# A change to a kernel

A Trainium2 kernel in raw Bass. Each change is traced through the code before it is run; then its result is given, and at the end why.

## The inputs

From the reference program:

~~~python
D_MODEL = 1024
BATCH = 1
SEQ = 256
DEPTH = 2
DEC_BATCH = 8
DEC_SEQ = 8
PAST_LEN = 2048
PAGE_SIZE = 128
N_META = 16
GDN_HEADS = 4
GDN_DK = 128
GDN_DV = 128
GDN_QK_W = GDN_HEADS * GDN_DK
GDN_V_W = GDN_HEADS * GDN_DV
GDN_CONV = 4
GDN_CONV_CH = 2 * GDN_QK_W + GDN_V_W
CHUNK = 64
SC_CH = D_MODEL - GDN_V_W
SC_CONV = 3
D_FF = 2816
NORM_EPS = 1e-6
L2_EPS = 1e-6
OFF_Q = 0
OFF_K = OFF_Q + GDN_QK_W
OFF_V = OFF_K + GDN_QK_W
OFF_Z = OFF_V + GDN_V_W
OFF_BETA = OFF_Z + GDN_V_W
OFF_A = OFF_BETA + GDN_HEADS
OFF_B = OFF_A + GDN_HEADS
OFF_C = OFF_B + SC_CH
OFF_H = OFF_C + SC_CH
PROJ_W = OFF_H + SC_CH
kernel_name = "hymba_gdn_shortconv_macaron_step"
_drawn_inputs = setup_inputs
def setup_inputs(seed: int = 0) -> dict:
    key = jax.random.key(seed)
    ks = jax.random.split(key, 20)
    nrm = jax.random.normal
    dt = jnp.exp(jax.random.uniform(ks[9], (DEPTH, GDN_HEADS), minval=math.log(1e-3), maxval=math.log(1e-1)))
    return {
        "x_prompt": nrm(ks[0], (BATCH, SEQ, D_MODEL), jnp.float32),
        "x_sample": nrm(ks[1], (DEC_BATCH, DEC_SEQ, D_MODEL), jnp.float32),
        "state_gdn": 0.1 * nrm(ks[2], (DEPTH, DEC_BATCH, GDN_HEADS, GDN_DK, GDN_DV), jnp.float32),
        "cache_gdn_conv": nrm(ks[3], (DEPTH, DEC_BATCH, GDN_CONV - 1, GDN_CONV_CH), jnp.float32),
        "cache_sconv": nrm(ks[4], (DEPTH, DEC_BATCH, SC_CONV - 1, SC_CH), jnp.float32),
        "meta_tokens": nrm(ks[5], (N_META, D_MODEL), jnp.float32),
        "w_in": nrm(ks[6], (DEPTH, D_MODEL, PROJ_W), jnp.float32) * D_MODEL ** -0.5,
        "w_out": nrm(ks[7], (DEPTH, D_MODEL, D_MODEL), jnp.float32) * D_MODEL ** -0.5,
        "conv_gdn": nrm(ks[8], (DEPTH, GDN_CONV, GDN_CONV_CH), jnp.float32) * GDN_CONV ** -0.5,
        "conv_sc": nrm(ks[10], (DEPTH, SC_CONV, SC_CH), jnp.float32) * SC_CONV ** -0.5,
        "a_log": jnp.log(jax.random.uniform(ks[11], (DEPTH, GDN_HEADS), minval=1.0, maxval=16.0)),
        "dt_bias": dt + jnp.log(-jnp.expm1(-dt)),
        "gdn_norm": 1.0 + 0.01 * nrm(ks[12], (DEPTH, GDN_DV), jnp.float32),
        "norm_gains": 1.0 + 0.01 * nrm(ks[13], (DEPTH, 6, D_MODEL), jnp.float32),
        "ffn1_gate": nrm(ks[14], (DEPTH, D_MODEL, D_FF), jnp.float32) * D_MODEL ** -0.5,
        "ffn1_up": nrm(ks[15], (DEPTH, D_MODEL, D_FF), jnp.float32) * D_MODEL ** -0.5,
        "ffn1_down": nrm(ks[16], (DEPTH, D_FF, D_MODEL), jnp.float32) * D_FF ** -0.5,
        "ffn2_gate": nrm(ks[17], (DEPTH, D_MODEL, D_FF), jnp.float32) * D_MODEL ** -0.5,
        "ffn2_up": nrm(ks[18], (DEPTH, D_MODEL, D_FF), jnp.float32) * D_MODEL ** -0.5,
        "ffn2_down": nrm(ks[19], (DEPTH, D_FF, D_MODEL), jnp.float32) * D_FF ** -0.5,
    }
def setup_inputs(seed=0):
    import zlib
    import numpy as np
    out = dict(_drawn_inputs(seed))
    spreads = {}
    factors = {}
    for name, (base, spread) in spreads.items():
        noise = np.random.default_rng([zlib.crc32(name.encode()), seed]).standard_normal(out[name].shape)
        drawn = base * np.exp(spread * noise) if base else spread * noise
        out[name] = jnp.asarray(drawn.astype(out[name].dtype))
    for name, factor in factors.items():
        out[name] = (out[name] * factor).astype(out[name].dtype)
    return out
~~~

## The kernel

This version passes the check below. Parts that the changes do not touch are left out, as marked.

~~~python
import itertools
from contextlib import ExitStack
import numpy as np
import concourse.bass as bass
from concourse import mybir
F32 = mybir.dt.float32
F32R = mybir.dt.float32r
ALU = mybir.AluOpType
ACT = mybir.ActivationFunctionType
P = 128
DEPTH = 2
D_MODEL = 1024
KT = D_MODEL // P
HEADS = 4
N_PROMPT, N_META = 256, 16
SEQS, SEQ_T = 8, 8
N_SAMPLE = SEQS * SEQ_T
T = N_PROMPT + N_SAMPLE + N_META
TT = 3
TP = TT * P
C_TILE = 2
# ... lines 22 to 25 left out
QKV_T = 12
# ... lines 27 to 37 left out
AT_IN = N_UP + N_DOWN
AT_OUT = AT_IN + N_IN
# ... lines 40 to 45 stand in the diff
PR_DOWN = (N_UP, PR_UP[1] + N_UP)
PR_IN = N_UP + N_DOWN
PR_OUT = PR_IN + 2 * N_IN
# ... lines 49 to 64 stand in the diff
READS = 2 * HEADS
# ... lines 66 to 81 left out
def delta_stages():
    after = {("kst",): [(("vt", C_TILE), LAG)]}
    for n, t in enumerate(ORDER):
        levels = LEVELS[t]
        after["vt", t] = []
        after["unit", t] = []
# ... lines 88 to 105 stand in the diff
        after["o_inv", t] = [(("o_cols", t), LAG)]
        after["rob", t] = [(("o_inv", t), 1)]
# ... lines 108 to 114 stand in the diff
        after["val_lo", half] = [(("val_hi", half), 1)]
        after["val_twin", half] = [(("val_lo", half), 1)]
    pairs = [(h, half) for half in range(2) for h in range(HEADS)]
    for k, (h, half) in enumerate(pairs):
# ... lines 119 to 154 left out
    for i, at in conv_at.items():
# ... lines 156 to 168 left out
        at = (TILE_OF["z", n] + 1 - first) * PARTS
# ... lines 170 to 184 left out
    after = delta_stages()
    followers = {name: [] for name in after}
    for name, before in after.items():
# ... lines 188 to 197 left out
    at = {}
    def fill(now):
        chosen, products = [], 0
# ... lines 201 to 233 left out
    for step in mixer_steps():
        if step[0] in EVACUATED_BY and step != ("o", C_TILE):
# ... lines 236 to 241 left out
    def __init__(self, sem, per_layer=0, by=1):
        self.sem, self.per, self.by = sem, per_layer, by
    def at(self, n, layer=0):
        return (layer * self.per + n + 1) * self.by
class Chain:
    def __init__(self, engine, sem):
        self.engine, self.sem, self.n = engine, sem, 0
    def step(self, ins):
        ins.then_inc(self.sem, 1)
        self.n += 1
        self.engine.wait_ge(self.sem, self.n)
def decoder_trunk(nc, io):
    ctx = ExitStack()
    with ctx:
# ... lines 256 to 264 left out
        def sb(name, shape, dt=F32):
            return place(name, shape, dt, region(size(shape)))
        def stack(at, *specs):
            out = []
            for name, shape, dt in specs:
                out.append(place(name, shape, dt, at))
                at += (size(shape) + 31) // 32 * 32
            return out, at
# ... lines 273 to 285 left out
        EPSC = sb("EPSC", [P, 2])
        HIST_G = sb("HIST_G", [P, DEPTH, QKV_T, SEQS, G_HIST])
# ... lines 288 to 293 stand in the diff
        sq_at = region(3 * TP * 4)
        (SQX0, SQX1, ACCY), sq_end = stack(sq_at, ("SQX0", [P, TP], F32), ("SQX1", [P, TP], F32), ("ACCY", [P, TP], F32))
# ... lines 296 to 307 left out
        SEQ_EL = sb("SEQ_EL", [P, HEADS, SEQS + 1])
        SEQ_GB = sb("SEQ_GB", [P, HEADS, SEQS + 1])
# ... lines 310 to 316 stand in the diff
        (QKV, UEXT, ZS, BY, QKM), at = stack(
            at, ("QKV", [P, QKV_T, TP], F32), ("UEXT", [P, 4, S_LEN], F32), ("ZS", [P, HEADS, T], F32),
# ... lines 319 to 324 stand in the diff
        SQ8 = place("SQ8", [P, KT, T], F32, at - size([P, KT, T]))
# ... lines 326 to 329 left out
        (VS, CV0, CV1, RB2), at = stack(g_at, ("VS", [P, TT, HEADS, P], F32), ("CV0", [P, G_LEN], F32),
                                   ("CV1", [P, G_LEN], F32), ("RB2", [P, T], F32))
# ... lines 332 to 337 left out
        (DA, EGB, KST), at = stack(y_at, ("DA", [P, TT, HEADS, P], F32), ("EGB", [P, HEADS, P], F32),
                                   ("KST", [P, HEADS, P], F32))
# ... lines 340 to 342 left out
        KSP, VSP = [KSP0, KSP1], [VSP0, VSP1]
# ... lines 344 to 350 stand in the diff
        def sig(name, per, by=1):
            return Signal(ctx.enter_context(nc.semaphore(name)), per, by)
        def sem(name):
            return ctx.enter_context(nc.semaphore(name))
        in_x = [sem(f"in_x{m}") for m in range(KT)]
        in_par, in_masks, in_hist, in_gate = sem("in_par"), sem("in_masks"), sem("in_hist"), sem("in_gate")
# ... lines 357 to 359 left out
        raw_in = [[sig(f"raw_in{i}_{half}", 0, 16) for half in range(2)] for i in range(SLOTS)]
# ... lines 361 to 367 stand in the diff
        x_cols, x_root, x_inv, x_rows, x_rb = (sig(n, 3) for n in ("x_cols", "x_root", "x_inv", "x_rows", "x_rb"))
# ... lines 369 to 373 left out
        tap0, conv_done = sig("tap0", QKV_T + 4), sig("conv_done", QKV_T)
# ... lines 375 to 380 left out
        new_hist, qk_hist = sig("new_hist", 2), sig("qk_hist", 1)
        key_norm, seq_copied = sig("key_norm", 1), sig("seq_copied", 1)
        small = sig("small", 1 + TT)
        to_act, to_dve = sig("to_act", 3 + TT), sig("to_dve", 1 + TT)
# ... lines 385 to 391 stand in the diff
        seq_spread = sig("seq_spread", 2 * HEADS)
        key_hi, key_lo, key_twin = sig("key_hi", 2), sig("key_lo", 2), sig("key_twin", 2)
        val_hi, val_lo, val_twin = sig("val_hi", 2), sig("val_lo", 2), sig("val_twin", 2)
        o_inv, o_full = sig("o_inv", TT), sig("o_full", TT)
# ... lines 396 to 398 left out
        def mask(name, width=P):
            return MK[:, MASKS.index(name), 0:width]
        def heads_of(ap):
            return ap.unsqueeze(1).to_broadcast([P, HEADS, P])
# ... lines 403 to 408 left out
        def bank(i):
# ... lines 410 to 425 stand in the diff
        GCOL = CUM[:, 24:36].rearrange("p (t h) -> p t h", t=TT)
# ... lines 427 to 431 left out
        Y_ROWS, X_ROWS = PS[:, 7, 0:TP], PS[:, 6, 0:TP]
# ... lines 433 to 452 left out
        STEPS = mixer_steps()
# ... lines 454 to 456 left out
        NTH = {step: sum(other[0] == step[0] for other in STEPS[:n]) for n, step in enumerate(STEPS)}
        SEQ_NAMES = [name for name in GROUP_ORDER if name[0] == "sn"]
        SEQ_BUF = [SB0, SB1]
        def quad(n):
            return slice(n * QUAD, (n + 1) * QUAD)
# ... lines 462 to 468 stand in the diff
            chunks = [n % CHUNKS for n in range(slot_of(layer, c), layer * CHUNKS + c, SLOTS)]
# ... lines 470 to 484 left out
        def hidden(buf, c, n):
# ... lines 486 to 492 stand in the diff
                    if at <= c < at + N_UP:
# ... lines 494 to 498 left out
            def load_half(layer, c, half):
                slot, cols = slot_of(layer, c), piece(c, half)
                sp.dma_start(RAW[slot][:, cols], source(layer, c)[:, cols]).then_inc(raw_in[slot][half].sem, 16)
# ... lines 502 to 508 stand in the diff
                sp.dma_start(X[:, m, :], io["x"][:, m, :]).then_inc(in_x[m], 16)
            sp.dma_start(PAR_ALL[:, :, :], io["par"]).then_inc(in_par, 16)
# ... lines 511 to 518 left out
            sp.dma_start(MK[:, 0:2, :], io["masks"][:, 0:2, :]).then_inc(in_ones, 16)
            load(0, 2)
            for layer in range(DEPTH):
                for c in range(CHUNKS):
# ... lines 523 to 528 stand in the diff
                        sp.dma_start(HIST_G[:, :, :, :, :], io["hist_g"]).then_inc(in_hist, 16)
                        sp.dma_start(HIST_S[:, :, :, :, :], io["hist_s"]).then_inc(in_hist, 16)
                        sp.dma_start(GATE_P[:, :, :, :], io["gate_p"].partition_broadcast(P)).then_inc(in_gate, 16)
                    if c == 4 and layer > 0:
                        sp.wait_ge(w8_lo.sem, w8_lo.at(0, layer - 1))
                        sp.dma_start(W8R[:, :], io["w_8"][layer]).then_inc(w8_in.sem, 16)
                    if c == 8:
                        if layer > 0:
                            sp.wait_ge(states_out.sem, states_out.at(1, layer - 1))
                        sp.dma_start(SEQ_S[:, :, :, :], io["states"][layer]).then_inc(states_in.sem, 16)
                    if (layer, c) >= (0, SLOTS):
                        load(layer, c)
            for g in range(KT // 2):
                sp.wait_ge(y_done.sem, y_done.at(g))
# ... lines 543 to 549 stand in the diff
            for buf in (*SQX, *SQY, ACCX):
# ... lines 551 to 553 left out
            for layer in range(DEPTH):
# ... lines 555 to 567 left out
                for step in STEPS:
                    what, t = step[0], step[-1]
                    if what == "evac" and TILES[t][0] == "qkv":
                        n = TILES[t][1]
                        pool.wait_ge(proj_read.sem, proj_read.at(t, layer))
                        pool.tensor_copy(NEW_G[:, n, 0, :], EXT[:, n, G_SEQ0 - G_HIST:G_SEQ0])
# ... lines 574 to 579 stand in the diff
                            pool.dma_start(io["new_g"][layer], NEW_G[:, :, :, :]).then_inc(hist_out.sem, 16)
                    elif what == "evac" and TILES[t][0] == "h":
# ... lines 582 to 585 left out
                        if n == 3:
                            ins.then_inc(new_hist.sem, 1)
                            pool.wait_ge(new_hist.sem, new_hist.at(1, layer))
                            pool.dma_start(io["new_s"][layer], NEW_S[:, :, :, :]).then_inc(hist_out.sem, 16)
                pool.wait_ge(evac["dve"].sem, evac["dve"].at(LEFT_PSUM["st", 1][1], layer))
                pool.dma_start(io["state_p"][layer], PR_S[:, :, :]).then_inc(states_out.sem, 16)
                pool.wait_ge(evac["dve"].sem, evac["dve"].at(LEFT_PSUM[SEQ_NAMES[-1]][1], layer))
# ... lines 593 to 599 stand in the diff
                if layer == DEPTH:
                    return
                slot, cols = slot_of(layer, c), piece(c, half)
                act.wait_ge(*landed(layer, c, half))
                act.activation(WH[slot][:, cols], RAW[slot][:, cols], ACT.Copy).then_inc(split_hi.sem, 1)
# ... lines 605 to 705 left out
            def evacuated(ins):
                ins.then_inc(evac["act"].sem, 1)
            def group(name, layer):
                act.wait_ge(filled.sem, filled.at(GROUP_INDEX[name], layer))
                return heads_bank(name)
# ... lines 711 to 715 left out
            def mixer(layer):
                act.preload_act_table(ACT.Exp)
                for step in STEPS:
# ... lines 719 to 751 left out
                    elif what == "gb":
                        act.wait_ge(dd_raw.sem, dd_raw.at(NTH[step], layer))
                        act.activation(DA[:, t, :, :], DA[:, t, :, :], ACT.Exp).then_inc(dd_exp.sem, 1)
                        evacuated(act.activation(QKM[:, t, :, :], heads_bank(step), ACT.Exp))
                    elif what == "vt":
                        act.wait_ge(key_norm.sem, key_norm.at(0, layer))
# ... lines 758 to 768 stand in the diff
                        for q in sorted(KEY_HI[t], key=lambda q: q != t):
                            ins = act.activation(KSP[t][quad(q), :, :], KTL[quad(t), C_TILE, :, :], ACT.Copy)
                        ins.then_inc(key_hi.sem, 1)
                    elif what == "key_twin":
                        act.wait_ge(key_lo.sem, key_lo.at(NTH["key_lo", t], layer))
                        one, two = KEY_LO[t]
# ... lines 775 to 782 left out
                        act.wait_ge(val_lo.sem, val_lo.at(NTH["val_lo", t], layer))
# ... lines 784 to 837 left out
            for layer in range(DEPTH):
                ffn(layer, 0)
                act.wait_ge(w8_in.sem, w8_in.at(0, layer))
                if layer > 0:
                    act.wait_ge(small.sem, small.at(0, layer - 1))
                act.activation(W8X[:, :, 0:2 * HEADS], W8R[:, :].rearrange("p (k c) -> p k c", k=KT),
                               ACT.Copy).then_inc(w8_hi.sem, 1)
                boundary(layer, 0)
                mixer(layer)
                boundary(layer, 1)
# ... lines 848 to 854 stand in the diff
                if layer == DEPTH:
                    return
                slot, cols = slot_of(layer, c), piece(c, half)
                dve.wait_ge(split_hi.sem, split_hi.at(PIECE[c] + half, layer))
                dve.tensor_tensor(WL[slot][:, cols], RAW[slot][:, cols], WH[slot][:, cols].bitcast(F32),
                                  ALU.subtract).then_inc(split_lo.sem, 1)
# ... lines 861 to 1002 left out
            def group(name, layer):
                dve.wait_ge(filled.sem, filled.at(GROUP_INDEX[name], layer))
                return heads_bank(name)
            def evacuated(ins):
                ins.then_inc(evac["dve"].sem, 1)
# ... lines 1008 to 1011 left out
            def mixer(layer):
                for step in STEPS:
# ... lines 1014 to 1078 left out
                    elif what == "unit":
# ... lines 1080 to 1119 stand in the diff
                        ks = group(step, layer)
# ... lines 1121 to 1138 left out
                        dve.wait_ge(key_hi.sem, key_hi.at(NTH["key_hi", t], layer))
# ... lines 1140 to 1142 left out
                        dve.wait_ge(val_hi.sem, val_hi.at(NTH["val_hi", t], layer))
# ... lines 1144 to 1150 left out
                        dve.wait_ge(val_twin.sem, val_twin.at(NTH["val_twin", half], layer))
# ... lines 1152 to 1225 left out
            for layer in range(DEPTH):
                ffn(layer, 0)
                dve.wait_ge(w8_hi.sem, w8_hi.at(0, layer))
                dve.tensor_tensor(W8X[:, :, 2 * HEADS:], W8R[:, :].rearrange("p (k c) -> p k c", k=KT),
                                  W8X[:, :, 0:2 * HEADS].bitcast(F32), ALU.subtract).then_inc(w8_lo.sem, 1)
                boundary(layer, 0)
                mixer(layer)
                boundary(layer, 1)
# ... lines 1234 to 1240 stand in the diff
                pe.matmul(out, wh, xl, start=False, stop=False)
# ... lines 1242 to 1245 left out
            def split(layer, c, half):
                pe.wait_ge(split_lo.sem, split_lo.at(PIECE[c] + half, layer))
# ... lines 1248 to 1308 left out
            def ffn(layer, s):
# ... lines 1310 to 1328 left out
                def down_tile(m):
                    for half in range(2):
# ... lines 1331 to 1335 left out
                        for q in range(DH):
                            f = half * DH + q
                            if m == 0:
# ... lines 1339 to 1347 stand in the diff
                    pe.matmul(Y_COLS[:, t:t + 1], ACCY[:, tcols(t)], mask("ones", 1), start=(t == 0), stop=False)
                pe.wait_ge(y_sq.sem, y_sq.at(j * KT + KT - 1, layer))
                for t in range(TT):
# ... lines 1351 to 1358 stand in the diff
            def bank_free(name, layer):
                index = GROUP_INDEX[name]
                if index >= 3:
                    evacuated(GROUP_ORDER[index - 3], layer)
                if index == 2:
                    pe.wait_ge(proj_read.sem, proj_read.at(4, layer))
            def per_head_products(name, layer, lhsT, rhs, transpose=False):
                bank_free(name, layer)
                out = heads_bank(name)
                for h in range(HEADS):
                    if transpose:
                        ins = pe.transpose(out[:, h, :], lhsT(h), mask("ident"))
                    else:
                        ins = pe.matmul(out[:, h, :], lhsT(h), rhs(h), start=True, stop=True)
                ins.then_inc(filled.sem, 1)
# ... lines 1374 to 1377 left out
            def mixer(layer):
# ... lines 1379 to 1385 stand in the diff
                        entry(layer, 1, AT_IN, T, True)
                    elif what == "part":
                        _, i, part = step
# ... lines 1389 to 1445 left out
                    elif what == "x":
                        _, t, m = step
                        if m == 2:
# ... lines 1449 to 1477 stand in the diff
                        h, half = t // 2, t % 2
                        if t == 0:
                            pe.wait_ge(states_in.sem, states_in.at(0, layer))
                            pe.wait_ge(proj_read.sem, proj_read.at(3, layer))
                            pe.wait_ge(q_decayed.sem, q_decayed.at(ORDER.index(C_TILE), layer))
                        for s in range(half * SEQS // 2, (half + 1) * SEQS // 2):
                            own = slice(s * SEQ_T, (s + 1) * SEQ_T)
                            cols = slice(N_PROMPT + s * SEQ_T, N_PROMPT + (s + 1) * SEQ_T)
# ... lines 1486 to 1504 left out
                    elif what == "ks":
                        evacuated(("st", ORDER[ORDER.index(t) - 1]), layer)
# ... lines 1507 to 1514 stand in the diff
                        part = slice(META_AT, META_AT + N_META) if t == C_TILE else slice(0, P)
                        per_head_products(step, layer, lambda h: KTL[part, t, h, :], lambda h: NVP[part, t, h, :])
                    elif what == "o" and t != C_TILE:
                        evacuated(("nv", t), layer)
                        pe.wait_ge(q_decayed.sem, q_decayed.at(ORDER.index(t), layer))
# ... lines 1520 to 1526 left out
                    elif what == "sn":
                        _, h, half = step
                        pe.wait_ge(key_twin.sem, key_twin.at(NTH["key_twin", half], layer))
# ... lines 1530 to 1544 left out
                        pe.wait_ge(o_inv.sem, o_inv.at(NTH["o_inv", t], layer))
# ... lines 1546 to 1580 left out
def constants():
    at = np.arange(P)
    chunk = np.where(at < N_SAMPLE, at // SEQ_T, np.where(at < META_AT + N_META, SEQS, SEQS + 1))
    row, col = at[:, None], at[None, :]
    same = chunk[:, None] == chunk[None, :]
    found = {
        "ident": row == col, "ones": row >= 0, "incl_full": row <= col, "incl_seq": (row <= col) & same,
# ... lines 1588 to 1594 stand in the diff
        found[f"bar_{name}"] = np.where(found[f"incl_{name}"], 0.0, BARRED)
# ... lines 1596 to 1602 stand in the diff
def layout(a):
# ... lines 1604 to 1609 left out
    def pairs(w):
# ... lines 1611 to 1621 left out
    order = [first_of[kind] + n for kind, n in TILES]
# ... lines 1623 to 1634 stand in the diff
    }
# ... lines 1636 to 1639 left out
def kernel(**inputs):
# ... lines 1641 to 1643 left out
    arrays, io = {}, {}
    for name, a in layout({k: np.asarray(v) for k, v in inputs.items()}).items():
        arrays[f"in_{name}"] = np.ascontiguousarray(a)
        io[name] = nc.dram_tensor(f"in_{name}", a.shape, F32, kind="ExternalInput").ap()
    for name, shape in OUTS.items():
        io[name] = nc.dram_tensor(f"out_{name}", shape, F32, kind="ExternalOutput").ap()
# ... lines 1650 to 1658 left out
~~~

## The check

Each version is built for the chip and then run in the instruction-level simulator with its race detector on. The run must end, and the outputs must be finite and agree with the reference within bounds. A version can fail by a data race, a semaphore race, a deadlock, NaN or inf, wrong values, a read of memory that it has not written, or a refusal by the build. The simulator fills memory that was never written with NaN and refuses most reads of bytes that still belong to an earlier tile.

## Change 1, to the kernel above

~~~diff
--- before.py
+++ after.py
@@ -40,6 +40,7 @@
 CHUNKS = 2 * (N_UP + N_DOWN) + N_IN + N_OUT
 FIRST_CHUNK = (AT_UP[0], AT_IN, AT_UP[1])
 LAST_CHUNK = (AT_IN - 1, AT_UP[1] - 1, CHUNKS - 1)
+LAST_BUT_ONE = (LAST_CHUNK[0] - 1, LAST_CHUNK[2] - 1)
 SLOTS = 3
 OUT_BANK = [2, 0, 1, 3]
 PR_UP = (0, N_UP + N_DOWN + 2 * N_IN + 2 * N_OUT)
@@ -49,16 +50,15 @@
 PRODUCTS = 2 * (N_UP + N_DOWN) + 2 * N_IN + 2 * N_OUT
 C_GAIN, C_CG, C_CS, C_GN = 0, 48, 96, 108
 N_PAR = 109
-MASKS = ["ident", "ones", "incl_full", "incl_seq", "same_seq", "pair",
-         "lv2", "lv4", "lv8", "lv8_meta", "lv16", "lv32", "lv64",
-         "bar_full", "bar_seq"]
+MASKS = ["ident", "ones", "incl_full", "incl_seq", "same_seq", "bar_full", "bar_seq"]
+SMALL_MASKS = ["pair", "ident", "lv2", "lv4", "lv8", "lv8_meta", "lv16"]
 LEVELS = {0: [2, 4, 8, 16, 32, 64], 1: [2, 4, 8, 16, 32, 64], 2: [2, 4, 8]}
 ORDER = [2, 0, 1]
 PARTS = 3
 PART_KT = [(0, 3), (3, 6), (6, KT)]
 LAG = 2
 PER_SLOT = 2
-NO_PRODUCTS = ("unit", "nt", "o_inv", "o_low", "spread", "key_hi", "key_lo", "key_twin", "val_hi", "val_lo", "val_twin", "mirror")
+NO_PRODUCTS = ("unit", "nt", "o_inv", "o_low", "spread", "key_hi", "key_lo", "key_twin", "val_hi", "val_lo", "val_twin", "mirror", "place")
 SQUARE = 32
 BEHIND = ("rob", "o_inv", "o_low")
 QUAD = 32
@@ -88,18 +88,23 @@
         after["nt", t] = [(("unit", t), 1)]
         for m in levels:
             after["x", t, m] = [(("nt", t), 1) if m == 2 else (("y", t, m // 2), LAG)]
-            if m < levels[-1]:
-                after["y", t, m] = [(("x", t, m), LAG)]
+            if m == SQUARE:
+                after["place", t] = [(("mirror", t, m // 2), 1)]
+            if m == 2 * SQUARE:
+                after["x", t, m].append((("place", t), 1))
+                after["yt", t, m] = [(("x", t, m), LAG)]
+                continue
+            after["y", t, m] = [(("x", t, m), LAG)]
+            if m > 2:
+                after["y", t, m].append((("mirror", t, m // 2), 1))
+            if m < SQUARE:
                 after["mirror", t, m] = [(("y", t, m), 1)]
-            else:
-                after["yt", t, m] = [(("x", t, m), LAG)]
-            if m > 2:
-                after["yt" if m == levels[-1] else "y", t, m].append((("mirror", t, m // 2), 1))
-        after["kt", t] = [(("x", t, levels[-1]), 1)]
+        inverse = ("mirror", t, levels[-1]) if t == C_TILE else ("yt", t, levels[-1])
+        after["kt", t] = [(inverse, 1)] if t == C_TILE else [(("x", t, levels[-1]), 1)]
         if n > 0:
             after["ks", t] = [(("st", ORDER[n - 1]), LAG), (("vt", t), LAG)]
         read = ("ks", t) if n > 0 else ("kst",)
-        after["nv", t] = [(("yt", t, levels[-1]), LAG), (read, LAG), (("vt", t), LAG)]
+        after["nv", t] = [(inverse, LAG), (read, LAG), (("vt", t), LAG)]
         after["o", t] = [(("nv", t), LAG), (("kt", t), LAG)]
         after["st", t] = [(("o", t), 0), (("kt", t), LAG)]
         after["o_cols", t] = [(("o", t), LAG)]
@@ -108,7 +113,7 @@
         after["o_low", t] = [(("rob", t), 1)]
     after["st", C_TILE] = [(("nv", C_TILE), LAG), (("kt", C_TILE), LAG)]
     for half in range(2):
-        after["key_hi", half] = [(("kt", C_TILE), 1), (("kst",) if half else ("yt", C_TILE, LEVELS[C_TILE][-1]), LAG)]
+        after["key_hi", half] = [(("kt", C_TILE), 1), (("kst",) if half else ("y", C_TILE, LEVELS[C_TILE][-1]), LAG)]
         after["key_lo", half] = [(("key_hi", half), 1)]
         after["key_twin", half] = [(("key_lo", half), 1)]
         after["val_hi", half] = [(("nv", C_TILE), 1)]
@@ -288,6 +293,7 @@
         HIST_S = sb("HIST_S", [P, DEPTH, 4, SEQS, S_HIST])
         GATE_P = sb("GATE_P", [P, DEPTH, 2, HEADS])
         MK = sb("MK", [P, len(MASKS), P])
+        SMK = sb("SMK", [P, len(SMALL_MASKS), SQUARE])
         IND = sb("IND", [P, SEQS + 1])
         IND4 = sb("IND4", [P, SEQS // 2])
         RB = sb("RB", [P, T])
@@ -310,7 +316,8 @@
         SSQ = sb("SSQ", [P, TT, 2 * HEADS])
         h_at = region(2 * FT * T * 4)
         (HH, HL), h_end = stack(h_at, ("HH", [P, FT, T], F32R), ("HL", [P, FT, T], F32R))
-        (NI, MI), e_end = stack(h_at, ("NI", [P, TT, HEADS, P], F32), ("MI", [P, TT, HEADS, P], F32))
+        (KTL, MI, _), e_end = stack(h_at, ("KTL", [P, TT, HEADS, P], F32), ("MI", [P, C_TILE, HEADS, P], F32),
+                                    ("VSPARE", [P, HEADS, P], F32))
         (EXT,), at = stack(e_end - size([P, 2 * HEADS, G_LEN]), ("EXT", [P, QKV_T, G_LEN], F32))
         (OH, _, OL), _ = stack(at, ("OH", [P, HEADS, TP], F32R), ("OV", [P, HEADS, TP], F32),
                                   ("OL", [P, HEADS, TP], F32R))
@@ -319,6 +326,14 @@
             ("BY", [P, 4, T], F32), ("QKM", [P, TT, HEADS, P], F32))
         assert at <= h_end, (at - h_at, h_end - h_at)
         per_tile = size([P, HEADS, P])
+        NB, MB, N64 = [], [], []
+        for t in range(TT):
+            home = h_at + (TT + C_TILE if t == C_TILE else t) * per_tile
+            (nb, mb, n64), _ = stack(home, (f"NB{t}", [P, HEADS, SQUARE], F32), (f"MB{t}", [P, HEADS, SQUARE], F32),
+                                     (f"N64_{t}", [2 * SQUARE, HEADS, 2 * SQUARE], F32))
+            NB.append(nb)
+            MB.append(mb)
+            N64.append(n64)
         SB0 = place("SB0", [P, HEADS, P], F32R, at - (TT - C_TILE) * per_tile)
         SB1 = place("SB1", [P, HEADS, P], F32R, sq_at)
         VSP0 = place("VSP0", [P, HEADS, P], F32R, h_at + (TT + C_TILE) * per_tile)
@@ -344,7 +359,7 @@
         assert at <= y_end
         assert cursor[0] <= nc.sbuf_usable_end, (cursor[0], nc.sbuf_usable_end)
         XB = {0: XM0[:, :, :], 1: XM1[:, :, :], 2: EGB[:, :, :]}
-        NVP, KTL = DA, NI
+        NVP = DA
         PS = ctx.enter_context(nc.psum_tensor("PS", [P, 8, 512], F32))
         GROUP_ORDER, LEFT_PSUM, N_EVAC = delta_groups()
         GROUP_INDEX = {name: n for n, name in enumerate(GROUP_ORDER)}
@@ -361,7 +376,7 @@
         w8_in, states_in = sig("w8_in", 1, 16), sig("states_in", 1, 16)
         w8_hi, w8_lo = sig("w8_hi", 1), sig("w8_lo", 1)
         split_hi, split_lo = sig("split_hi", PIECE[-1]), sig("split_lo", PIECE[-1])
-        products = sig("products", PRODUCTS)
+        products, first_cols = sig("products", PRODUCTS), sig("first_cols", 2)
         x_hi, x_lo, x_sq, x_new = (sig(n, 3 * KT) for n in ("x_hi", "x_lo", "x_sq", "x_new"))
         y_copied, y_sq, y_scaled = (sig(n, 3 * KT) for n in ("y_copied", "y_sq", "y_scaled"))
         x_acc, y_acc = sig("x_acc", 3), sig("y_acc", 3 * (KT - 1))
@@ -385,7 +400,8 @@
         gate_g = sig("gate_g", 1)
         dd_raw, dd_exp = sig("dd_raw", TT), sig("dd_exp", TT)
         pair_set, turned = sig("pair_set", TT), sig("turned", TT)
-        mirrored = sig("mirrored", sum(len(levels) - 1 for levels in LEVELS.values()))
+        mirrored = sig("mirrored", sum(m < SQUARE for levels in LEVELS.values() for m in levels))
+        inverse_blank, placed = sig("inverse_blank", 1), sig("placed", C_TILE)
         filled = sig("filled", len(GROUP_ORDER))
         evac = {"dve": sig("evac_dve", N_EVAC["dve"]), "act": sig("evac_act", N_EVAC["act"])}
         kst_zero = sig("kst_zero", 1)
@@ -410,16 +426,18 @@
             return PS[:, i, :]
         def heads_bank(name):
             return PS[:, 5 + GROUP_INDEX[name] % 3, :].rearrange("p (h n) -> p h n", h=HEADS)
-        def by_blocks(ap, m):
-            return ap.rearrange("p h (b m) -> p h b m", m=m)
+        def small_mask(name):
+            return SMK[:, SMALL_MASKS.index(name), :]
+        def block(b):
+            return slice(b * SQUARE, (b + 1) * SQUARE)
+        def small_bank(name, n):
+            return heads_bank(name)[:, :, 0:n]
+        def even(ap, m):
+            return ap.rearrange("p h (b two m) -> p h b two m", two=2, m=m)[:, :, :, 0, :]
         def half_bank(name, m):
-            return by_blocks(heads_bank(name)[:, :, 0:P // 2], m)
+            return small_bank(name, SQUARE // 2).rearrange("p h (b m) -> p h b m", m=m)
         def flat(ap):
             return ap.rearrange("p h n -> p (h n)")
-        def blocks(ap, m, parity):
-            if len(ap.shape) == 2:
-                return ap.rearrange("p (b two m) -> p b two m", two=2, m=m)[:, :, parity, :]
-            return ap.rearrange("p h (b two m) -> p h b two m", two=2, m=m)[:, :, :, parity, :]
         GATE_ROWS = PS[0:4 * HEADS, 5 + GROUP_INDEX["gate_rows",] % 3, 0:T]
         P16 = PS[:, 4, 0:48].rearrange("p (t c) -> p t c", t=TT)
         CUM = PS[:, 5 + GROUP_INDEX["cum",] % 3, :]
@@ -462,7 +480,7 @@
         KEY_HI, KEY_LO = [(0, 1), (0, 1)], [(2, 3), (2, 3)]
         VAL_HI, VAL_LO = [(0, 2), (1, 3)], [(1, 3), (0, 2)]
         SILUS = [TILES[step[1]] for step in STEPS if step[0] == "silu"]
-        block = ctx.enter_context(nc.Block())
+        program = ctx.enter_context(nc.Block())
         def slot_of(layer, c):
             return (layer * CHUNKS + c) % SLOTS
         def loads_before(layer, c, half):
@@ -486,7 +504,7 @@
             return buf[:, c, 0:n]
         def seqs(ap):
             return ap.rearrange("p (s t) -> p s t", s=SEQS)
-        @block.sync
+        @program.sync
         def _(sp):
             def source(layer, c):
                 for s, at in enumerate(AT_UP):
@@ -502,7 +520,13 @@
             def load(layer, c):
                 if (layer, c) >= (0, SLOTS):
                     old = ahead(layer, c, -SLOTS) if c >= SLOTS else (layer - 1, c - SLOTS + CHUNKS)
+                    if old[1] in LAST_BUT_ONE:
+                        sp.wait_ge(first_cols.sem, first_cols.at(LAST_BUT_ONE.index(old[1]), old[0]))
+                        load_half(layer, c, 0)
                     sp.wait_ge(products.sem, products.at(end_of_chunk(old[1]), old[0]))
+                    if old[1] in LAST_BUT_ONE:
+                        load_half(layer, c, 1)
+                        return
                 for half in halves(c):
                     load_half(layer, c, half)
             def load_x(m):
@@ -523,6 +547,7 @@
                     if (layer, c) == (0, 4):
                         sp.dma_start(W8R[:, :], io["w_8"][0]).then_inc(w8_in.sem, 16)
                         sp.dma_start(MK[:, 2:, :], io["masks"][:, 2:, :]).then_inc(in_masks, 16)
+                        sp.dma_start(SMK[:, :, :], io["small_masks"]).then_inc(in_masks, 16)
                         sp.dma_start(IND[:, :], io["ind"]).then_inc(in_masks, 16)
                         sp.dma_start(IND4[:, :], io["ind4"]).then_inc(in_masks, 16)
                     if (layer, c) == (0, 6):
@@ -543,7 +568,7 @@
                 own = slice(2 * g, 2 * g + 2)
                 sp.dma_start(io["y"][:, own, :], X[:, own, 0:N_PROMPT + N_SAMPLE]).then_inc(out_sem, 16)
             sp.wait_ge(out_sem, 16 * KT // 2)
-        @block.gpsimd
+        @program.gpsimd
         def _(pool):
             for buf in (XH, XL):
                 pool.memset(buf[:, :, T:TP].bitcast(F32), 0.0)
@@ -574,6 +599,12 @@
                         ins = pool.tensor_copy(NEW_G[:, n, 1:, :], seqs(EXT[:, n, G_SEQ0:])[:, :, SEQ_T:])
                         if n == 2 * HEADS - 1:
                             ins.then_inc(qk_hist.sem, 1)
+                            pool.wait_ge(qk_hist.sem, qk_hist.at(0, layer))
+                            pool.wait_ge(conv_done.sem, conv_done.at(n, layer))
+                            pool.memset(MI[:, :, :, :], 0.0)
+                            for home in N64[0:C_TILE]:
+                                ins = pool.memset(home[:, :, :], 0.0)
+                            ins.then_inc(inverse_blank.sem, 1)
                         if n == QKV_T - 1:
                             ins.then_inc(new_hist.sem, 1)
                             pool.wait_ge(new_hist.sem, new_hist.at(0, layer))
@@ -593,7 +624,7 @@
                 pool.dma_start(io["state_s"][layer], SEQ_S[:, :, :, :]).then_inc(states_out.sem, 16)
             pool.wait_ge(states_out.sem, states_out.at(1, DEPTH - 1))
             pool.wait_ge(hist_out.sem, hist_out.at(1, DEPTH - 1))
-        @block.scalar
+        @program.scalar
         def _(act):
             ch = Chain(act, chain_act)
             def split_high(layer, c, half):
@@ -758,11 +789,20 @@
                         scaled_copy(VS[:, t, :, :], step, layer, NK[:, t, :])
                     elif what == "kt":
                         act.wait_ge(evac["act"].sem, evac["act"].at(LEFT_PSUM["cum",][1], layer))
-                        act.wait_ge(mirrored.sem, mirrored.at(NTH["mirror", t, LEVELS[t][-2]], layer))
+                        if t != C_TILE:
+                            act.wait_ge(filled.sem, filled.at(GROUP_INDEX["x", t, LEVELS[t][-1]], layer))
                         scaled_copy(KTL[:, t, :, :], step, layer, KTS[:, t, :])
+                    elif what == "place":
+                        act.wait_ge(inverse_blank.sem, inverse_blank.at(0, layer))
+                        act.wait_ge(mirrored.sem, mirrored.at(NTH["mirror", t, SQUARE // 2], layer))
+                        for b in range(2):
+                            act.activation(N64[t][block(b), :, block(b)], NB[t][block(b), :, :], ACT.Copy)
+                        for b in (3, 2, 1, 0):
+                            ins = act.activation(MI[block(b), t, :, block(b)], MB[t][block(b), :, :], ACT.Copy)
+                        ins.then_inc(placed.sem, 1)
                     elif what == "key_hi":
                         if t == 0:
-                            act.wait_ge(filled.sem, filled.at(GROUP_INDEX["yt", C_TILE, LEVELS[C_TILE][-1]], layer))
+                            act.wait_ge(filled.sem, filled.at(GROUP_INDEX["y", C_TILE, LEVELS[C_TILE][-1]], layer))
                         else:
                             act.wait_ge(filled.sem, filled.at(GROUP_INDEX["kst",], layer))
                         act.wait_ge(evac["act"].sem, evac["act"].at(LEFT_PSUM["kt", C_TILE][1], layer))
@@ -848,7 +888,7 @@
                 act.wait_ge(new_hist.sem, new_hist.at(1, layer))
                 ffn(layer, 1)
                 boundary(layer, 2)
-        @block.vector
+        @program.vector
         def _(dve):
             ch = Chain(dve, chain_dve)
             def split_low(layer, c, half):
@@ -1080,40 +1120,47 @@
                         if NTH[step] == 0:
                             dve.wait_ge(qk_hist.sem, qk_hist.at(0, layer))
                         own(("kk", t), layer)
-                        ch.step(dve.tensor_tensor(MI[:, t, :, :], DA[:, t, :, :], heads_of(mask("pair")), ALU.mult))
-                        dve.tensor_tensor(MI[:, t, :, :], heads_of(mask("ident")), MI[:, t, :, :],
-                                          ALU.subtract).then_inc(pair_set.sem, 1)
+                        for b in range(P // SQUARE):
+                            pairs = small_mask("pair")[block(b), :].unsqueeze(1).to_broadcast([SQUARE, HEADS, SQUARE])
+                            ins = dve.tensor_tensor(MB[t][block(b), :, :], DA[block(b), t, :, block(b)], pairs, ALU.mult)
+                        ch.step(ins)
+                        ident = small_mask("ident").unsqueeze(1).to_broadcast([P, HEADS, SQUARE])
+                        dve.tensor_tensor(MB[t][:, :, :], ident, MB[t][:, :, :], ALU.subtract).then_inc(pair_set.sem, 1)
                     elif what == "nt":
                         dve.wait_ge(pair_set.sem, pair_set.at(NTH["unit", t], layer))
-                        dve.transpose(flat(NI[:, t, :, :]), flat(MI[:, t, :, :])).then_inc(turned.sem, 1)
+                        dve.transpose(flat(NB[t][:, :, :]), flat(MB[t][:, :, :])).then_inc(turned.sem, 1)
                     elif what == "mirror":
                         _, t, m = step
                         own(("y", t, m), layer)
-                        if m < SQUARE:
-                            ins = dve.transpose(flat(MI[:, t, :, :]), flat(NI[:, t, :, :]))
-                        else:
-                            for low in range(0, P, 2 * SQUARE):
-                                top, bottom = slice(low, low + SQUARE), slice(low + SQUARE, low + 2 * SQUARE)
-                                ins = dve.transpose(MI[top, t, :, bottom], NI[bottom, t, :, top])
-                        ins.then_inc(mirrored.sem, 1)
+                        dve.transpose(flat(MB[t][:, :, :]), flat(NB[t][:, :, :])).then_inc(mirrored.sem, 1)
                     elif what == "x":
                         _, t, m = step
                         group(step, layer)
-                        name = "lv8_meta" if t == C_TILE and m == 8 else f"lv{m}"
-                        if m == LEVELS[t][-1]:
-                            evacuated(dve.tensor_tensor(XB[t], heads_bank(step), heads_of(mask(name)), ALU.mult))
+                        if m == 2 * SQUARE:
+                            evacuated(dve.tensor_copy(XB[t][m:P, :, 0:m], heads_bank(step)[m:P, :, 0:m]))
+                        elif m == SQUARE:
+                            for b in (1, 3):
+                                ins = dve.tensor_copy(XB[t][block(b), :, 0:m], small_bank(step, m)[block(b), :, :])
+                            evacuated(ins)
                         else:
-                            low = blocks(mask(name), m, 0).unsqueeze(1).to_broadcast([P, HEADS, P // (2 * m), m])
-                            evacuated(dve.tensor_tensor(by_blocks(XB[t][:, :, 0:P // 2], m), half_bank(step, m), low, ALU.mult))
+                            name = "lv8_meta" if t == C_TILE and m == 8 else f"lv{m}"
+                            low = small_mask(name)[:, 0:SQUARE // 2].unsqueeze(1).to_broadcast([P, HEADS, SQUARE // 2])
+                            evacuated(dve.tensor_tensor(XB[t][:, :, 0:SQUARE // 2], small_bank(step, SQUARE // 2), low, ALU.mult))
                     elif what == "y":
                         _, t, m = step
-                        even = blocks(NI[:, t, :, :], m, 0)
                         group(step, layer)
-                        evacuated(dve.tensor_tensor(even, even, half_bank(step, m), ALU.subtract))
+                        if m == SQUARE:
+                            dve.wait_ge(inverse_blank.sem, inverse_blank.at(0, layer))
+                            out = small_bank(step, m)
+                            dve.tensor_scalar(N64[t][block(1), :, block(0)], out[block(1), :, :], -1.0, None, ALU.mult)
+                            dve.tensor_scalar(MI[block(2), t, :, block(3)], out[block(2), :, :], -1.0, None, ALU.mult)
+                            evacuated(dve.tensor_scalar(MI[block(0), t, :, block(1)], out[block(0), :, :], -1.0, None, ALU.mult))
+                        else:
+                            evacuated(dve.tensor_tensor(even(NB[t][:, :, :], m), even(NB[t][:, :, :], m), half_bank(step, m),
+                                                        ALU.subtract))
                     elif what == "yt":
                         _, t, m = step
-                        odd = blocks(MI[:, t, :, :], m, 1)
-                        evacuated(dve.tensor_tensor(odd, odd, blocks(group(step, layer), m, 1), ALU.subtract))
+                        evacuated(dve.tensor_scalar(MI[0:m, t, :, m:P], group(step, layer)[0:m, :, 0:m], -1.0, None, ALU.mult))
                     elif what in ("kst", "ks"):
                         t = C_TILE if what == "kst" else t
                         act_group(("vt", t), layer)
@@ -1234,7 +1281,7 @@
                 dve.wait_ge(new_hist.sem, new_hist.at(1, layer))
                 ffn(layer, 1)
                 boundary(layer, 2)
-        @block.tensor
+        @program.tensor
         def _(pe):
             def three(out, wh, wl, xh, xl, first, last):
                 pe.matmul(out, wh, xh, start=first, stop=False)
@@ -1339,9 +1386,14 @@
                                 pe.wait_ge(h_lo.sem, h_lo.at(s * FT + f, layer))
                             ins = three(PS[:, down_bank(m), 0:n], *block_of(layer, AT_DOWN[s] + 2 * m + half, q), HH[:, f, 0:n], HL[:, f, 0:n],
                                         f == 0, f == FT - 1)
+                            if (m, half, q) == (KT - 1, 0, KT - 1):
+                                ins.then_inc(first_cols.sem, 1)
                         ins.then_inc(products.sem, 1)
                 for m in range(KT):
                     down_tile(m)
+            def keep_busy(n):
+                for _ in range(n):
+                    pe.matmul(PS[:, 6, 0:P], mask("ident"), mask("ident"), start=True, stop=True)
             def out_norm(layer, j):
                 pe.wait_ge(y_acc.sem, y_acc.at(j * (KT - 1) + KT - 2, layer))
                 for t in range(TT):
@@ -1351,8 +1403,13 @@
                     ins = pe.matmul(Y_COLS[:, t:t + 1], SQY[(KT - 1) % 2][:, tcols(t)], mask("ones", 1), start=False,
                                     stop=(t == TT - 1))
                 ins.then_inc(y_cols.sem, 1)
+                last = (layer, j) == (DEPTH - 1, 2)
+                if not last:
+                    keep_busy(2 if j == 1 else 4)
                 pe.wait_ge(y_inv.sem, y_inv.at(j, layer))
                 rows(RC[:, 1, :], Y_ROWS).then_inc(y_rows.sem, 1)
+                if not last:
+                    keep_busy(7)
             def evacuated(name, layer):
                 engine, count = LEFT_PSUM[name]
                 pe.wait_ge(evac[engine].sem, evac[engine].at(count, layer))
@@ -1379,7 +1436,7 @@
                 def mirror_made(t, m):
                     pe.wait_ge(mirrored.sem, mirrored.at(NTH["mirror", t, m], layer))
                 if layer == 0:
-                    pe.wait_ge(in_masks, 48)
+                    pe.wait_ge(in_masks, 64)
                 for step in STEPS:
                     what, t = step[0], step[-1]
                     if what == "entry":
@@ -1449,29 +1506,48 @@
                             pe.wait_ge(turned.sem, turned.at(NTH["nt", t], layer))
                         else:
                             evacuated(("y", t, m // 2), layer)
-                        if m == LEVELS[t][-1]:
-                            per_head_products(step, layer, lambda h: DA[:, t, h, :], lambda h: NI[:, t, h, :])
-                        else:
-                            bank_free(step, layer)
-                            for h in range(HEADS):
-                                ins = pe.matmul(half_bank(step, m)[:, h, :, :], DA[:, t, h, :], blocks(NI[:, t, h, :], m, 0),
-                                                start=True, stop=True)
-                            ins.then_inc(filled.sem, 1)
+                        if m == 2 * SQUARE:
+                            pe.wait_ge(placed.sem, placed.at(NTH["place", t], layer))
+                        bank_free(step, layer)
+                        out = heads_bank(step)
+                        for h in range(HEADS):
+                            if m == 2 * SQUARE:
+                                ins = pe.matmul(out[m:P, h, 0:m], DA[0:m, t, h, m:P], N64[t][:, h, :], start=True, stop=True)
+                            elif m == SQUARE:
+                                for b in (0, 2):
+                                    ins = pe.matmul(out[block(b + 1), h, 0:m], DA[block(b), t, h, block(b + 1)],
+                                                    NB[t][block(b), h, :], start=True, stop=True)
+                            else:
+                                for b in range(P // SQUARE):
+                                    ins = pe.matmul(half_bank(step, m)[block(b), h, :, :], DA[block(b), t, h, block(b)],
+                                                    even(NB[t][block(b), :, :], m)[:, h, :, :], start=True, stop=True)
+                        ins.then_inc(filled.sem, 1)
                     elif what == "y":
-                        evacuated(("x", *step[1:]), layer)
-                        t = step[1]
-                        if step[2] > 2:
-                            mirror_made(t, step[2] // 2)
+                        _, t, m = step
+                        evacuated(("x", t, m), layer)
+                        if m > 2:
+                            mirror_made(t, m // 2)
+                        bank_free(step, layer)
+                        out = heads_bank(step)
+                        for h in range(HEADS):
+                            if m == SQUARE:
+                                pe.matmul(out[block(1), h, 0:m], MB[t][block(1), h, :], XB[t][block(1), h, 0:m], start=True, stop=True)
+                                for b in (0, 2):
+                                    ins = pe.matmul(out[block(b), h, 0:m], XB[t][block(b + 1), h, 0:m], MB[t][block(b + 1), h, :],
+                                                    start=True, stop=True)
+                            else:
+                                for b in range(P // SQUARE):
+                                    ins = pe.matmul(out[block(b), h, 0:SQUARE // 2], MB[t][block(b), h, :],
+                                                    XB[t][block(b), h, 0:SQUARE // 2], start=True, stop=True)
+                        ins.then_inc(filled.sem, 1)
+                    elif what == "yt":
+                        _, t, m = step
+                        evacuated(("x", t, m), layer)
                         bank_free(step, layer)
                         for h in range(HEADS):
-                            ins = pe.matmul(heads_bank(step)[:, h, 0:P // 2], MI[:, t, h, :], XB[t][:, h, 0:P // 2],
+                            ins = pe.matmul(heads_bank(step)[0:m, h, 0:m], XB[t][m:P, h, 0:m], MI[m:P, t, h, m:P],
                                             start=True, stop=True)
                         ins.then_inc(filled.sem, 1)
-                    elif what == "yt":
-                        evacuated(("x", *step[1:]), layer)
-                        t = step[1]
-                        mirror_made(t, step[2] // 2)
-                        per_head_products(step, layer, lambda h: XB[t][:, h, :], lambda h: MI[:, t, h, :])
                     elif what == "kt":
                         per_head_products(step, layer, lambda h: kT(tcols(t))[:, h, :], None, transpose=True)
                     elif what == "read":
@@ -1507,8 +1583,17 @@
                         per_head_products(step, layer, lambda h: kT(tcols(t))[:, h, :], lambda h: PR_S[:, h, :])
                     elif what == "nv":
                         evacuated(("kst",) if t == C_TILE else ("ks", t), layer)
-                        evacuated(("yt", t, LEVELS[t][-1]), layer)
-                        per_head_products(step, layer, lambda h: MI[:, t, h, :], lambda h: VS[:, t, h, :])
+                        if t == C_TILE:
+                            mirror_made(t, LEVELS[t][-1])
+                            bank_free(step, layer)
+                            for h in range(HEADS):
+                                for b in range(P // SQUARE):
+                                    ins = pe.matmul(heads_bank(step)[block(b), h, :], MB[t][block(b), h, :], VS[block(b), t, h, :],
+                                                    start=True, stop=True)
+                            ins.then_inc(filled.sem, 1)
+                        else:
+                            evacuated(("yt", t, LEVELS[t][-1]), layer)
+                            per_head_products(step, layer, lambda h: MI[:, t, h, :], lambda h: VS[:, t, h, :])
                     elif what == "st":
                         evacuated(("nv", t), layer)
                         evacuated(("kt", t), layer)
@@ -1588,7 +1673,7 @@
         "same_seq": same,
         "pair": (row + 1 == col) & (row % 2 == 0),
     }
-    for m in (2, 4, 8, 16, 32, 64):
+    for m in (2, 4, 8, 16):
         found[f"lv{m}"] = (row // (2 * m) == col // (2 * m)) & (row // m % 2 == 1) & (col // m % 2 == 0)
     found["lv8_meta"] = found["lv8"] & (row >= META_AT)
     for name in ("full", "seq"):
@@ -1596,7 +1681,15 @@
     masks = np.stack([np.broadcast_to(found[name], (P, P)) for name in MASKS], axis=1).astype(np.float32)
     ind = (chunk[:, None] == np.arange(SEQS + 1)[None, :]).astype(np.float32)
     ind4 = (at[:, None] % QUAD // SEQ_T == np.arange(SEQS // 2)[None, :]).astype(np.float32)
-    return masks, ind, ind4
+    small = np.zeros((P, len(SMALL_MASKS), SQUARE), np.float32)
+    inside = at % SQUARE
+    for n, name in enumerate(SMALL_MASKS):
+        width = SQUARE if name in ("pair", "ident") else SQUARE // 2
+        m = 0 if width == SQUARE else int(name[2:].split("_")[0])
+        j = np.arange(width)
+        cols = j if width == SQUARE else j // m * 2 * m + j % m
+        small[:, n, 0:width] = found[name][row, at[:, None] - inside[:, None] + cols[None, :]]
+    return masks, small, ind, ind4
 def features_first(a):
     a = a.reshape(*a.shape[:-1], a.shape[-1] // P, P)
     return np.moveaxis(a, -1, 0)
@@ -1623,12 +1716,12 @@
     w_8 = w[:, :, gates_at:rest].reshape(L, KT, P, 8).transpose(0, 2, 1, 3).reshape(L, P, KT * 8)
     par = np.concatenate([a["norm_gains"].reshape(L, -1, P), a["conv_gdn"].reshape(L, -1, P),
                           a["conv_sc"].reshape(L, -1, P), a["gdn_norm"].reshape(L, 1, P)], axis=1)
-    masks, ind, ind4 = constants()
+    masks, small_masks, ind, ind4 = constants()
     hist_g = a["cache_gdn_conv"].reshape(L, SEQS, G_HIST, QKV_T, P).transpose(4, 0, 3, 1, 2)
     hist_s = a["cache_sconv"].reshape(L, SEQS, S_HIST, 4, P).transpose(4, 0, 3, 1, 2)
     return {
         "x": x, "par": par.transpose(2, 0, 1), "hist_g": hist_g, "hist_s": hist_s,
-        "gate_p": np.stack([a["a_log"], a["dt_bias"]], axis=1), "masks": masks, "ind": ind, "ind4": ind4,
+        "gate_p": np.stack([a["a_log"], a["dt_bias"]], axis=1), "masks": masks, "small_masks": small_masks, "ind": ind, "ind4": ind4,
         "w_up": np.stack(up, axis=1), "w_down": np.stack(down, axis=1), "w_in": pairs(tiles[:, order]),
         "w_8": w_8, "w_out": pairs(in_tiles(a["w_out"])),
         "states": a["state_gdn"].transpose(0, 3, 1, 2, 4),
~~~

### Trace

1. Hunks in order.
   - `LAST_BUT_ONE` names two chunks. `MASKS` shrinks to 7, and `SMALL_MASKS` holds 7 of width 32. "place" joins `NO_PRODUCTS`.
   - The step graph ends at "mirror" 8 for tile 2. Tiles 0 and 1 get y32, place, x64 and yt64. `key_hi` 0 follows y8.
   - `SMK` is new. `KTL` takes the old `NI` region, `MI` keeps two tiles, and `NB`, `MB`, `N64` live inside per-tile slots.
   - Signals `first_cols`, `inverse_blank` and `placed` are new; `mirrored` is resized. `block` becomes a slice helper and the program object is `program`.
   - sync: split reload, `SMK` DMA. gpsimd: memsets. scalar: kt, place, key_hi. vector: unit, nt, mirror, x, y, yt. tensor: `first_cols`, `keep_busy`, mask count, products by 32-row blocks. Host: small masks.

2. Early reload. `LAST_BUT_ONE[0] = AT_IN - 2`; three chunks later is `AT_IN + 1`. The old chunk is the down chunk m = 7, half 0. PE increments `first_cols` at `(m, half, q) == (KT - 1, 0, KT - 1)`, after weight tiles q = 0..7, columns 0..1023. Does the new half 0 stop at 1024? `piece` is left out, but `pairs` packs two tiles of 8 blocks, so the chunk is 2048 wide and half of it is 1024. TensorE matmuls complete in program order, so q = 0..7 are finished. PE had waited for the split of those columns, so `RAW` is free too. WH is rewritten only after `raw_in` lands, hence after `first_cols`.

3. Counts: s = 0 gives 1 and s = 1 gives 2 in layer 0, then 3 and 4. `first_cols.at(index, old[0])` asks for 1, then for `at(1, 0)` = 2 on the chunk c = 1 of layer 1. The later half waits for `products`. The counts match.

4. Masks DMA: `MK`, `SMK`, `IND`, `IND4` make 4 × 16 = 64, and PE waits for 64. Does Vector read `SMK` sooner? Its first read is in "unit", after the `own(("kk", t), layer)` wait on a product that PE issues past its own wait. Ordered. Whether another engine waits on `in_masks` at 48 is not printed.

5. Slots. `per_tile` is 4·128·4 = 2048 bytes. `NB` 512, `MB` 512, `N64` 1024 fill exactly 2048. Tiles 0 and 1 sit under `KTL[0]`, `KTL[1]`; tile 2 sits at slot 5, `VSPARE`; `MI` is slots 3 and 4. The total of six slots is unchanged, and MK shrinks by 8·512 while SMK adds 896 bytes.

6. The memset against the EXT overlay. EXT's first 8 channels cover the tail of these slots. Pool waits for `qk_hist` (its own reads) and `conv_done.at(n, layer)` with n = 7, the eighth convolution, then clears `MI` and two `N64`. The code treats n = 7 as the last q/k tile already. Does anything before `conv_done` 8 need Pool later? `qk_hist` is incremented before the wait, and Scalar's and Vector's printed `new_hist` waits come after the mixer. No cycle appears in printed lines.

7. Does the memset wipe placed values? Scalar's place waits for `inverse_blank.at(0, layer)`, and so does Vector's y32. Both write afterwards. NB and MB bytes are disjoint from N64, so unit may run beside the memset.

8. Unit: four Vector products on `MB[t][block(b)]`, all operands in quadrant b, shape [32, 4, 32]; then ident minus that behind `ch.step(ins)`. VectorE's queue is strict FIFO, so the last one's increment follows the others. nt transposes [128, 128] in 32×32 blocks, which turns every `NB` block individually. This is the block size the Trainium skill states for the Vector transpose.

9. Level m = 2, tile 0: PE writes `half_bank(step, m)[block(b), h]` with 8 blocks of 2 columns, 16 columns. The mask uses `j // m * 2 * m + j % m`, the same even columns. y writes 16 columns, and Vector subtracts them from `even(NB, 2)`. Mirror rewrites MB after `own(y)`, so PE has finished reading MB. m = 16: one block of 16, last mirror. `mirrored` totals 4 + 4 + 3 = 11, as its sum gives.

10. m = 32. x: rows b = 0, 2 into quadrants 1, 3; Vector copies exactly blocks 1 and 3. y: `MB[1]ᵀ·X` into quadrant 1 gives N X, stored negated in `N64[block 1, block 0]`. `Xᵀ·MB` into quadrants 0 and 2 gives the transposed form, stored in `MI` above the diagonal. Orientation is right. The Trainium skill's PSUM page warns of different row tiles writing one bank and quadrant: here each quadrant has one row tile within a group, and the block products likewise map b to quadrant b. Every product has `start=True` and none accumulates, so cleared bits do not matter.

11. m = 64: x = `DA[0:64, 64:128]ᵀ·N64` into rows 64..127; the copy reads just those. yt = `XB[64:128]ᵀ·MI[64:128, 64:128]` into rows 0..63, negated into `MI[0:64, 64:128]`. PE has waited for `placed` and y32's evacuation, so all four MI sub-blocks are present, the lower one zero from the memset. Partition starts are 0, 32, 64, 96 throughout.

12. Is anything still reading when `KTL[t]` overwrites NB, MB, N64? Scalar waits for `filled` of x64. That product follows place and y32, whose readers of MB and NB are all earlier. For tile 2, KTL slot 2 is separate; PE's kt follows y8, whose wait on Vector carries unit's `qk_hist` wait. Ordered against EXT reads.

13. `VSP0` lies on `NB[2]`, `MB[2]`. val_hi follows nv, which reads MB last. Its exact wait is left out, but it needs nv's evacuated result, so PE is done. key_hi 0 now waits for `filled` y8, the last reader of `XB[2]`. KSP0's address is not printed, but any reader formerly covered at yt has its counterpart at y8, and nv's read of MB is in slot 5.

14. `keep_busy` writes `PS[:, 6, 0:P]`. Could a reader of bank 6 be live? X_ROWS there was consumed before the products whose `y_acc` and `y_sq` PE has waited for; the mixer groups precede them as well. Y_ROWS is bank 7. Y_COLS is read by another engine right after `y_cols`; its bank is in lines left out and would matter only if 6. ident is MK index 0, in the early DMA.

15. Host: `small` indexes `found[name]` as [P, width], "lv8_meta" parses to 8, and both callers take four values. `lv32`, `lv64` are no longer named in printed lines.

16. No printed line yields a fault. The riskiest new access is `KTL[t]` written over NB, MB and N64, closed by `act.wait_ge(filled.sem, filled.at(GROUP_INDEX["x", t, LEVELS[t][-1]], layer))`. Residual doubts are Y_COLS's bank beside `keep_busy`, and unseen mask waits. The forecast is a pass.

Verdict before the run: it passes the check (chance of passing: 83 in 100).

### Result

The version passed the check.

## Why change 1 passed

A near version failed with a data race:

~~~text
RaceCondition: Single-core race (core 0)
WRITE(MI_98) without proper synchronization with prior op READ(EXT_100) which is Pool instruction #40, but this WRITE is only synchronized with Pool instructions through #31.
Prior Instruction I-722 :  PL TensorCopy out=[dt.float32@NEW_G_87_set+84:[[324, 128], [1, 24]]] in=[dt.float32@EXT_100_set+1372:[[4356, 128], [11, 8], [1, 3]]] 
Current Instruction I-736 :  PL Memset wait:S[conv_done]>=8 out=[dt.float32@MI_98_set:[[1024, 128], [1, 1024]]] mode=Const constant=0 
~~~

From that version to this one:

~~~diff
--- before.py
+++ after.py
@@ -600,4 +600,5 @@
                         if n == 2 * HEADS - 1:
                             ins.then_inc(qk_hist.sem, 1)
+                            pool.wait_ge(qk_hist.sem, qk_hist.at(0, layer))
                             pool.wait_ge(conv_done.sem, conv_done.at(n, layer))
                             pool.memset(MI[:, :, :, :], 0.0)
~~~

The weakest place is the early clearing of the inverse's storage. `MI` shares its bytes with channels 3 to 6 of `EXT`, and Pool now runs `pool.memset(MI[:, :, :, :], 0.0)` in the middle of the pass in which it copies history out of `EXT`. Offset 1372 lies in channel 3 (3·363 = 1089, plus 283). Measured from `h_at`, `EXT` starts at 672, so that read begins at byte 6160, just inside `MI`, which starts at 6144.

`conv_done` covers the convolutions, not Pool's own copies. `pool.wait_ge(qk_hist.sem, qk_hist.at(0, layer))` covers those: the last q/k copy increments `qk_hist`. The near version lacks only that line. Its memset I-736 waits on `conv_done` >= 8 alone, is synchronized through Pool #31, and is not ordered after I-722, Pool #40.

The deciding rule comes from the message: Pool's program order does not count as an order between a read and a later write. The GPSIMD page states the hazard for partitions that a different core handles; both operands here start at partition 0, so each core meets its own partitions. The message is stricter; chip behaviour was not run. In the earlier kernel `MI` was first written in "unit", behind Vector's `qk_hist` wait.

The trace in hindsight. The forecast was right. Step 6 decided it: it put the memset over `EXT` and read the `qk_hist` wait as covering Pool's "own reads", which is what the near run shows. It did not ask why a wait on the same queue is needed, and step 16 ranked the `KTL` overwrite as riskier.

Step 15 has one false word: it says that both callers of `constants()` take four values, and the diff shows only one caller. Step 2's chunk width, step 13's `val_hi` wait and step 14's Y_COLS bank rested on left-out lines. The pass settles, for the simulator, the doubts about Y_COLS beside `keep_busy` and about unseen mask waits.

To carry over. When a clear is moved onto an engine that also reads the overlaid buffer, check that a semaphore covers that engine's own earlier reads as well as the other engines' reads.
